# A change to a kernel

A Trainium2 kernel in raw Bass. Each change is traced through the code before it is run; then its result is given, and at the end why.

## The inputs

From the reference program:

~~~python
D_MODEL = 1024
BATCH = 1
SEQ = 256
DEPTH = 2
DN_ALPHA = (2.0 * DEPTH) ** 0.25
DN_BETA = (8.0 * DEPTH) ** -0.25
LN_EPS = 1e-5
NEG_INF = -1e30
D_FF = 256 * ((8 * D_MODEL // 3 + 255) // 256)
MACARON_WEIGHT = 0.5
CONV_CH = D_MODEL
CONV_WIDTH = 31
SSM_D_INNER = D_MODEL
SSM_HEAD_DIM = 64
SSM_HEADS = SSM_D_INNER // SSM_HEAD_DIM
SSM_GROUPS = 4
SSM_HEADS_PER_GROUP = SSM_HEADS // SSM_GROUPS
SSM_STATE = 128
SSM_CONV_WIDTH = 4
SSM_CHUNK = 256
SSM_CONV_DIM = SSM_D_INNER + 2 * SSM_GROUPS * SSM_STATE
NSA_HEAD_DIM = 64
NSA_HEADS = D_MODEL // NSA_HEAD_DIM
NSA_KV_HEADS = 4
NSA_GQA = NSA_HEADS // NSA_KV_HEADS
CMP_LEN = 32
CMP_STRIDE = 16
CMP_HIDDEN = 2 * NSA_HEAD_DIM
SEL_BLOCK = 64
N_SELECT = 16
WINDOW = 512
Q_BLOCK = 64
FORCED_SCORE = 1e4
ROPE_THETA = 10000.0
N_BRANCH = 3
A_IN = 2 * CONV_CH
B_IN = 2 * SSM_D_INNER + 2 * SSM_GROUPS * SSM_STATE + SSM_HEADS
C_IN = NSA_HEADS * NSA_HEAD_DIM + 6 * NSA_KV_HEADS * NSA_HEAD_DIM + 3 * NSA_HEADS
def setup_inputs(seed=0):
    out = dict(first_inputs(seed))
    for name, value in second_inputs(seed + 1).items():
        if name != "x":
            out[name + "_2"] = value
    return out
def setup_inputs(seed=0):
    import zlib
    import numpy as np
    out = dict(_drawn_inputs(seed))
    spreads = {}
    factors = {'ada_b': 8.0,
     'conv_a_b': 8.0,
     'norm_a_g': 8.0,
     'norm_a_b': 8.0,
     'ssm_conv_b': 8.0,
     'ssm_a_log': 2.668,
     'ssm_d': 6.433,
     'ssm_norm_w': 8.0,
     'cmp_pe_k': 8.0,
     'cmp_pe_v': 8.0,
     'cmp_k_w1': 8.0,
     'cmp_k_w2': 8.0,
     'cmp_v_w1': 4.925,
     'cmp_v_w2': 4.173,
     'norm_mix_2': 3.054,
     'att_q_norm_2': 8.0,
     'att_k_norm_2': 8.0,
     'att_sinks_2': 61.792,
     'm_head_norm_2': 7.019}
    for name, (base, spread) in spreads.items():
        noise = np.random.default_rng([zlib.crc32(name.encode()), seed]).standard_normal(out[name].shape)
        drawn = base * np.exp(spread * noise) if base else spread * noise
        out[name] = __import__('jax').numpy.asarray(drawn.astype(out[name].dtype))
    for name, factor in factors.items():
        out[name] = (out[name] * factor).astype(out[name].dtype)
    return out
~~~

## The kernel

This version passes the check below. Parts that the changes do not touch are left out, as marked.

~~~python
from contextlib import ExitStack
import numpy as np
import concourse.bass as bass
from concourse import mybir
F32 = mybir.dt.float32
F32R = mybir.dt.float32r
BF16 = mybir.dt.bfloat16
ALU = mybir.AluOpType
ACT = mybir.ActivationFunctionType
AX = mybir.AxisListType.X
P = 128
S = 256
D = 1024
ND = D // P
DEPTH = 2
RING = 9
HIGH = 3
FF = 2816
NF = FF // P
FF2 = 4096
NF2 = FF2 // P
# ... lines 22 to 59 left out
E_OUT = E_BR + 8
E_FFN = E_OUT + 8
# ... lines 62 to 78 left out
    at, out = 0, {}
# ... lines 80 to 88 left out
CON = offsets([("ident", 128), ("mean", 128), ("ones", 128), ("neg", 128), ("tri", 384), ("eps", 1), ("eps2", 1),
# ... lines 90 to 96 left out
    con = np.zeros((P, CON["all"]), f)
# ... lines 98 to 149 left out
    return con, con1, con2
class Modulation:
# ... lines 152 to 158 stand in the diff
        return l * 6 + 2 + 3 * q + it
class Stream:
    def __init__(self, per_layer, landed, done, base=0):
        self.n, self.landed, self.done, self.base = per_layer, landed, done, base
# ... lines 163 to 166 left out
    def landed_value(self, l, i, rounds=0):
        return 16 * ((self.first(l) + i) // RING + 1 + rounds)
    def done_value(self, l, i, rounds=0):
# ... lines 170 to 176 stand in the diff
    cs=2, csr=2, cmx=2, cex=2, cp=2, ct=2, ptc=2, sc=16, nmx=16, ex=16, pr=16, tr=16, ptt=16, oc=4)
# ... lines 178 to 184 stand in the diff
    return (DEPTH * SIGNALS1[name] if name in SHARED else 0) + l * SIGNALS2[name] + k
class Buffers:
    pass
def memory(nc, ctx):
    def sb(name, n, dt=F32):
        return ctx.enter_context(nc.sbuf_tensor(name, [P, n], dt))
    def typed_twice(name, n):
        with nc.sbuf_tensor(name, [P, n], F32) as whole:
            pass
        return whole, sb(name + "_parts", n, F32R)
    m = Buffers()
    def tiles(a, n):
# ... lines 197 to 220 stand in the diff
    gr = sb("gr", 512)
    vb = sb("vb", 1024)
    small = sb("small", 512)
    sg = sb("sg", 1024)
    st = sb("st", 512)
    m.con = sb("con", CON["all"])
# ... lines 227 to 232 left out
    m.raw = sb("raw", 24)
    m.raw_moved = sb("raw_moved", 16)
    m.zero = sb("zero", 512, BF16)
    m.eb, m.pt = eb, pt
    m.ada = [buf[:, k * 1024:(k + 1) * 1024] for buf, n in ((xc, 4), (z, 2), (qr, 2)) for k in range(n)]
    m.ada_acc = eb[:, 0:1024]
# ... lines 239 to 252 stand in the diff
    m.yb = tiles(xp[:, 2048:4096], ND)
    m.xc = tiles(xc[:], NXB)
    m.pcmp = cmp_[:, 0:1024].rearrange("p (a h n) -> p a h n", a=2, h=16)
    m.ptc = cmp_[:, 1024:2048].rearrange("p (g t) -> p g t", g=4)
# ... lines 257 to 273 left out
    m.nmx = small[:, 436:444].rearrange("p (b r) -> p b r", b=2)
    m.sums = small[:, 444:452].rearrange("p (b r) -> p b r", b=2)
    m.fac = small[:, 452:460].rearrange("p (b r) -> p b r", b=2)
# ... lines 277 to 283 stand in the diff
    m.gate_b_raw = [(kraw, sg)[n // 4][:, (n % 4) * S:(n % 4 + 1) * S] for n in range(8)]
    m.gate_b_halves = [tiles(kraw[:], 4), tiles(sg[:], 4)]
    m.gate_b = tiles(xc[:, 2048:4096], ND)
# ... lines 287 to 292 left out
    m.mm = pt[:, 768:1536].rearrange("p (b t) -> p b t", b=2)
    m.e = eb[:].rearrange("p (b r k) -> p b r k", b=2, r=4)
    m.ptt = pt[:].rearrange("p (b k r q) -> p b k r q", b=4, k=2, r=4)
# ... lines 296 to 307 left out
    m.att = tiles(z[:, 0:1024], 4)
    m.hm = tiles(z[:, 1024:2048], 4)
    m.rt = small[:, 0:8].rearrange("p (a h) -> p a h", a=2)
    m.qkm = xc[:, 2048:2816].rearrange("p (b t) -> p b t", b=2)
# ... lines 312 to 318 stand in the diff
    at = ((m.first + i) % RING) * 1024
    return m.ring[:, at:at + 1024]
def chunk_tile(m, i, k, a=0, b=P):
    return chunk_of(m, i)[:, k * P + a:k * P + b]
def high_of(m, i):
    at = ((m.first + i) % HIGH) * 1024
    return m.high[:, at:at + 1024]
def low_of(m, i):
    at = ((m.first + i) % RING) * 1024
    return m.low[:, at:at + 1024]
def product3(mm, out, m, i, k, xh, xl, start, stop, cols=(0, P), **kw):
    a, b = k * P + cols[0], k * P + cols[1]
    hi, lo = high_of(m, i)[:, a:b], low_of(m, i)[:, a:b]
# ... lines 332 to 337 stand in the diff
    mm(out, xh, hi, start=start, stop=False)
    mm(out, xl, hi, start=False, stop=False)
    return mm(out, xh, lo, start=False, stop=stop)
def two(ps, bank, a=0, n=256):
    return ps[:, bank, a:a + 2 * n].rearrange("p (n t) -> p n t", n=2)
def stream_weights(sp, m, source, stream):
    def load(c, it=0):
        src = source[bass.ds(c + it * RING, 1)].rearrange("a p n -> (a p) n")
        slot = stream.slot(0, c)
        sp.wait_ge(stream.done, stream.done_value(0, c - RING, it))
        sp.dma_start(m.ring[:, slot * 1024:(slot + 1) * 1024], src).then_inc(stream.landed[slot], 16)
    whole = DEPTH * stream.n // RING
# ... lines 350 to 357 left out
        last = mm(m.ps[:, 7, j:j + 1], m.ada_acc[:, j * P:(j + 1) * P], m.con_of("ones", 1), start=True, stop=True)
# ... lines 359 to 368 left out
        last = nc.tensor.transpose(m.ps[:, 3, a * P:(a + 1) * P], m.ada_rows[:, a * P:(a + 1) * P], m.con_of("ident"))
    return last
def tensor1(nc, t, m, sem, stream, ada):
    ps, con = m.ps, m.con_of
    landed, done = stream.landed, stream.done
    mm = nc.tensor.matmul
    def layer(l):
        m.first = stream.first(l)
        at = lambda name, k: l * SIGNALS1[name] + k
        landed_at = lambda i, rounds=0: stream.landed_value(l, i, rounds)
        done_at = lambda i, rounds=0: stream.done_value(l, i, rounds)
        c1 = lambda name, n=P, at=0: m.conb[:, CON1[name] + at:CON1[name] + at + n]
        def low_made(i):
            if i < C_CK:
                t.wait_ge(sem["lo_g"], at("lo_g", NF + mix1(i) + 1))
# ... lines 384 to 395 left out
        def layer_norm(at, src, sq, mu_bank, var_bank, resid_k):
            accumulate_ones(mu_bank, src, resid_k[0], resid_k[1], con("mean")).then_inc(sem["mu"], 1)
# ... lines 398 to 400 left out
        def ffn(q, cb):
            if q == 1:
# ... lines 403 to 421 stand in the diff
            def down(i, f, fk, last=False):
                t.wait_ge(sem["lo_g"], at("lo_g", q * (NF + FRONT) + fk + 1))
                t.wait_ge(sem["hidlo"], at("hidlo", q * NF + fk + 1))
                for n in range(ND):
                    x = product3(mm, ps[:, n // 2, (n % 2) * S:(n % 2 + 1) * S], m, i, n, m.hidhi[:, f % 3],
                                 m.hidlo[:, f % 3], start=False, stop=last, skip_group_check=True)
                    if last and n in (1, 3, 5):
                        x.then_inc(sem["pairs"], 1)
                x.then_inc(done, 1)
# ... lines 431 to 442 stand in the diff
        layer_norm((0,), m.h, m.u, 4, 5, ("resid", 0))
        modulation_rows(t, mm, m, ada, ada.group(l, 1))
        unit = lambda j: 4 + j % 4
        j = 0
        for n in range(8):
# ... lines 448 to 451 left out
            if n == 0:
                low_made(C_GLU + 1)
                for k in range(ND):
                    t.wait_ge(sem["ulo"], at("ulo", 8 + k + 1))
# ... lines 456 to 517 left out
                t.wait_ge(sem["gcopy"], at("gcopy", n - 1))
# ... lines 519 to 526 left out
                t.wait_ge(sem["gcopy"], at("gcopy", 8))
# ... lines 528 to 590 left out
        for h in range(4):
            if h == 0:
                t.wait_ge(sem["kcmp"], at("kcmp", 1))
            elif h == 1:
                t.wait_ge(sem["vbc"], at("vbc", 1))
# ... lines 596 to 602 stand in the diff
                last = nc.tensor.transpose(ps[:, unit(j), n * P:(n + 1) * P],
                                           m.xc[:, f, (h // 2) * P:(h // 2 + 1) * P], con("ident"))
# ... lines 605 to 607 left out
            t.wait_ge(sem["mm"], at("mm", h + 1))
# ... lines 609 to 613 left out
        for a in range(2):
            t.wait_ge(sem["xdt"], at("xdt", 2 * a + 2))
# ... lines 616 to 622 left out
        t.wait_ge(sem["outm"], at("outm", 4))
        t.wait_ge(sem["xsilu"], at("xsilu", 16))
        t.wait_ge(sem["acsc"], at("acsc", 1))
        def inner(g):
            B, C = m.xc[:, 8 + g], m.xc[:, 12 + g]
# ... lines 628 to 635 stand in the diff
        decay(0)
        j += 1
        for h in range(16):
# ... lines 639 to 643 left out
            if h < 15:
                if r == 0:
                    if g == 0:
                        t.wait_ge(sem["csr"], at("csr", 2))
                    else:
                        t.wait_ge(sem["outm"], at("outm", 4 + g))
                elif r == 1:
                    t.wait_ge(sem["cbm"], at("cbm", g + 1))
                elif r == 2:
                    if g == 0:
                        t.wait_ge(sem["arg"], at("arg", 1))
                    else:
                        t.wait_ge(sem["gcopy"], at("gcopy", 8 + 2 * g))
                else:
                    t.wait_ge(sem["gcopy"], at("gcopy", 9 + 2 * g))
# ... lines 659 to 678 left out
                        t.wait_ge(sem["gcopy"], at("gcopy", 15))
# ... lines 680 to 694 left out
                t.wait_ge(sem["ex"], at("ex", i - 1))
# ... lines 696 to 700 left out
            last.then_inc(sem["sc"], 1)
        def turn(i):
            a = (i // 2) % 2
            t.wait_ge(sem["pr"], at("pr", i + 1))
            if i >= 1:
                t.wait_ge(sem["ptt"], at("ptt", i))
# ... lines 707 to 710 left out
            last.then_inc(sem["tr"], 1)
        def values(i2):
# ... lines 713 to 716 left out
                    t.wait_ge(sem["oc"], at("oc", g))
                for i in range(2):
                    mm(o[:, i], m.vb[:, g, i], m.ptc[:, g], start=i == 0, stop=False, skip_group_check=True)
            t.wait_ge(sem["ptt"], at("ptt", 2 * i2 + 2))
            for b in range(2):
                for k in range(a + 1):
                    for par in range(2):
                        last = mm(o[64 * par:64 * par + 64, :, a * P:(a + 1) * P],
                                  m.vt[:, b, k, g * 64:(g + 1) * 64],
                                  m.ptt[:, (2 * i2 + b) % 4, k, 2 * par:2 * par + 2], start=False, stop=a == 1 and b == 1 and k == 1,
                                  skip_group_check=True)
            last.then_inc(sem["pv"], 1)
# ... lines 729 to 741 left out
        t.wait_ge(sem["outm"], at("outm", 8))
        t.wait_ge(sem["gcopy"], at("gcopy", 16))
# ... lines 744 to 754 left out
                t.wait_ge(sem["gcopy"], at("gcopy", 17))
                gate_product(2, 1)
                t.wait_ge(sem["ysil"], at("ysil", 8))
                t.wait_ge(sem["gcopy"], at("gcopy", 18))
            elif i % 2 == 0 and i <= 10:
                t.wait_ge(sem["outm"], at("outm", 8 + i // 2))
# ... lines 761 to 763 left out
                    t.wait_ge(sem["gcopy"], at("gcopy", 19 + i // 2))
                else:
                    t.wait_ge(sem["outm"], at("outm", 8 + i // 2))
# ... lines 767 to 770 left out
                t.wait_ge(sem["ex"], at("ex", 15))
                t.wait_ge(sem["oc"], at("oc", 3))
# ... lines 773 to 778 left out
        t.wait_ge(sem["ex"], at("ex", 16))
# ... lines 780 to 782 left out
        t.wait_ge(sem["oc"], at("oc", 4))
# ... lines 784 to 787 left out
            t.wait_ge(sem["outm"], at("outm", 13 + n))
            out_product(C_PC + n, ps[:, unit(j), 0:S], m.oT)
            j += 1
        t.wait_ge(sem["outm"], at("outm", 24))
        for n in range(8):
            if n >= 4:
                t.wait_ge(sem["resid"], at("resid", 5 + n))
# ... lines 795 to 811 left out
def scalar1(nc, a, m, sem, stream, ada, par_source, aside, con_source, con_b, next_hi):
    ps, con = m.ps, m.con_of
    landed, done = stream.landed, stream.done
    act = nc.scalar.activation
    def layer(l):
        m.first = stream.first(l)
        at = lambda name, k: l * SIGNALS1[name] + k
        landed_at = lambda i, rounds=0: stream.landed_value(l, i, rounds)
        done_at = lambda i, rounds=0: stream.done_value(l, i, rounds)
        par = lambda name, at=0, n=1: m.par[:, PAR1[name] + at:PAR1[name] + at + n]
        bank = lambda j: 4 + j % 4
        def high(i, rounds=0):
            made = next_hi if i >= N1 and l == DEPTH - 1 else sem["hi"]
            act(high_of(m, i), chunk_of(m, i), ACT.Copy).then_inc(made, 1)
# ... lines 826 to 829 left out
        def high_u(i, dst):
            for n in range(ND):
                a.wait_ge(sem["umod"], at("umod", 8 * i + n + 1))
                act(dst[:, n], m.u[:, n], ACT.Identity, bias=m.entry[:, 32 * i + 8 + n:32 * i + 9 + n])\
                    .then_inc(sem["uhi"], 1)
        def whole_h(i):
            for n in range(ND):
                a.wait_ge(sem["whole"], at("whole", 8 * i + n + 1))
                last = act(m.h[:, n], m.h[:, n], ACT.Identity, bias=m.entry[:, 32 * i + 24 + n:32 * i + 25 + n])
            last.then_inc(sem["based"], 1)
        def later_high(i, rounds=0):
            a.wait_ge(landed[stream.slot(l, i)], landed_at(i, rounds))
            a.wait_ge(done, done_at(i - HIGH, rounds))
# ... lines 843 to 862 stand in the diff
            whole_h(2 * q)
            with a.Fori(0, 3) as it:
                for j in range(6):
# ... lines 866 to 872 stand in the diff
        def squares(k, src, dst, signal, k0, var_bank, park=False):
            for n in range(ND):
                a.wait_ge(sem[signal], at(signal, k0 + n + 1))
                act(dst[:, n], src[:, n], ACT.Square).then_inc(sem["sq"], 1)
            if park:
                a.dma_start(aside, src).then_inc(sem["aside"], 16)
# ... lines 879 to 886 left out
        for n in range(8):
            later_high(C_GLU + 2 * n + 3)
            a.wait_ge(done, done_at(C_GLU + 2 * n + 1))
# ... lines 890 to 921 left out
        for b, dst in enumerate((m.kc, m.vc)):
# ... lines 923 to 932 left out
            a.wait_ge(sem["cent"], at("cent", 8 + n + 1))
# ... lines 934 to 955 left out
        for n in range(NXB):
            if n % 2 == 0:
                a.wait_ge(done, done_at(C_GA + n // 2))
                act(m.gate_a[:, n // 2], ps[:, 2 + n // 2 % 2, 0:S], ACT.Copy).then_inc(sem["gcopy"], 1)
# ... lines 960 to 962 left out
            act(m.xc[:, n], m.xc[:, n], ACT.Silu).then_inc(sem["xsilu"], 1)
        j += 12
        a.wait_ge(done, done_at(C_CV + 1))
# ... lines 966 to 972 left out
        act(m.kcr, ps[:, bank(j), 0:60], ACT.Copy).then_inc(sem["kcr"], 1)
        j += 3
        act(m.gate_a[:], m.gate_a[:], ACT.Sigmoid).then_inc(sem["outsg"], 1)
        j += 4
        for n in range(2):
            later_high(gate_b(n))
# ... lines 979 to 985 stand in the diff
            a.wait_ge(sem["arg"], at("arg", h + 1))
# ... lines 987 to 991 left out
        def high_after(i, before):
            a.wait_ge(landed[stream.slot(l, i)], landed_at(i))
            a.wait_ge(done, done_at(before))
# ... lines 995 to 1009 left out
                    ACT.Copy).then_inc(sem["gcopy"], 1)
# ... lines 1011 to 1024 left out
        last.then_inc(sem["outsg"], 1)
# ... lines 1026 to 1029 left out
            a.wait_ge(sem["nmx"], at("nmx", i + 1))
            if i >= 2:
                a.wait_ge(sem["tr"], at("tr", i - 1))
# ... lines 1033 to 1035 left out
            last.then_inc(sem["ex"], 1)
        def turned(i):
            k = (i // 2) % 2
            a.wait_ge(sem["tr"], at("tr", i + 1))
            if i >= 4:
                a.wait_ge(sem["pv"], at("pv", (i - 4) // 2 + 1))
            act(m.ptt[:, i % 4, 0:k + 1].rearrange("p k r q -> p k (r q)"), ps[:, 2:3 + k, :], ACT.Copy)\
                .then_inc(sem["ptt"], 1)
        def heads_out(g):
            a.wait_ge(sem["pv"], at("pv", 2 * g + 2))
            act(m.oT[:, 2 * g:2 * g + 2], two(ps, 0), ACT.Copy).then_inc(sem["oc"], 1)
        def keep_gate(n, bank_):
            a.wait_ge(done, done_at(gate_c(n)))
            act(m.gate_c[:, n], ps[:, bank_, 0:S], ACT.Copy).then_inc(sem["gcopy"], 1)
# ... lines 1050 to 1062 left out
                    a.dma_start(m.h, aside).then_inc(sem["back"], 16)
# ... lines 1064 to 1068 left out
        act(m.gate_c[:], m.gate_c[:], ACT.Sigmoid).then_inc(sem["outsg"], 1)
# ... lines 1070 to 1088 left out
        last = nc.vector.tensor_scalar(m.ada_acc, m.ada[k], c, None, ALU.mult)
    else:
        last = nc.vector.scalar_tensor_tensor(m.ada_acc, m.ada[k], c, m.ada_acc, ALU.mult, ALU.add)
# ... lines 1092 to 1095 left out
def keep_columns(nc, v, m, ada, s):
    v.wait_ge(ada.columns, s + 1)
# ... lines 1098 to 1104 stand in the diff
    e = lambda k: m.entry[:, 32 * i + 8 * k:32 * i + 8 * k + 8]
    sc1 = m.sc1[:, 8 * i:8 * i + 8]
# ... lines 1107 to 1115 left out
def vector1(nc, v, m, sem, stream, ada, squared):
    ps, con = m.ps, m.con_of
    landed, done = stream.landed, stream.done
    tt, ts, stt = nc.vector.tensor_tensor, nc.vector.tensor_scalar, nc.vector.scalar_tensor_tensor
    def layer(l):
        m.first = stream.first(l)
        at = lambda name, k: l * SIGNALS1[name] + k
        landed_at = lambda i, rounds=0: stream.landed_value(l, i, rounds)
        done_at = lambda i, rounds=0: stream.done_value(l, i, rounds)
        par = lambda name, at=0, n=1: m.par[:, PAR1[name] + at:PAR1[name] + at + n]
        c1 = lambda name, n=P, at=0: m.conb[:, CON1[name] + at:CON1[name] + at + n]
        bank = lambda j: 4 + j % 4
        HIGHS = 3 * NF + MIX1
        def low(i, count):
            v.wait_ge(sem["hi"], at("hi", count))
            tt(low_of(m, i), chunk_of(m, i), high_of(m, i), ALU.subtract).then_inc(sem["lo"], 1)
# ... lines 1132 to 1145 left out
            v.wait_ge(sem["uhi"], at("uhi", 8 * i + n + 1))
            hi = (m.uhi if i == 1 else m.uhi_ffn)[:, n]
            stt(m.ulo[:, n], m.u[:, n], m.entry[:, 32 * i + 8 + n:32 * i + 9 + n], hi, ALU.add, ALU.subtract)\
                .then_inc(sem["ulo"], 1)
# ... lines 1150 to 1152 left out
                    .then_inc(sem["whole"], 1)
        def residual(k0, i, place, ready, lows):
            v.wait_ge(sem["based"], at("based", i + 1))
            for n in range(ND):
                ready(n)
                lows(n)
                stt(m.h[:, n], place(n), gate(i, n), m.h[:, n], ALU.mult, ALU.add).then_inc(sem["resid"], 1)
        def centre(k, src, bank_, k0, dst=None):
            v.wait_ge(sem["mu"], at("mu", k + 1))
            for n in range(ND):
                tt((src if dst is None else dst)[:, n], src[:, n], ps[:, bank_, 0:S], ALU.subtract).then_inc(sem["cent"], 1)
# ... lines 1164 to 1167 left out
        def norm(at, bank_, dst=None):
            centre(at[0], m.h, bank_, 0, dst)
            inverse_root(at[1], m.rs_h[:])
        def low_mix(i):
            v.wait_ge(sem["hi"], at("hi", 3 * NF + mix1(i) + 1))
            tt(low_of(m, i), chunk_of(m, i), high_of(m, i), ALU.subtract).then_inc(sem["lo_m"], 1)
        def first_low(q, c):
# ... lines 1175 to 1188 stand in the diff
            low(cb + 5, HIGHS * q + 6)
            whole_h(2 * q)
# ... lines 1191 to 1198 stand in the diff
                        add_modulation(nc, v, m, ada, ada.group(l, 2 * q, it), ada.summed_group(l, q, it), 2 * j + 1)
                    low(i + 5, HIGHS * q + 3 * fk + 6)
# ... lines 1201 to 1211 stand in the diff
            def ready(n):
                if n in (0, 2, 4):
                    v.wait_ge(sem["pairs"], at("pairs", 3 * q + n // 2 + 1))
                elif n == 6:
                    v.wait_ge(done, done_at(cb + 65))
# ... lines 1217 to 1228 left out
        def keep_mixed():
            v.wait_ge(ada.mixed, l + 1)
# ... lines 1231 to 1234 left out
        def mix_group(it, k, bank_):
            g = ada.group(l, 1, it)
            tile = (m.ada, m.ada_late)[it - 1][k]
            sums = ps[:, bank_:bank_ + 2, :]
# ... lines 1239 to 1269 left out
        def conv(dst, src, w, b, taps, lo, bank_, signal, beside=lambda k: None):
            sums = lambda n: ps[:, bank_ + (n - lo) // 2, (n - lo) % 2 * S:(n - lo) % 2 * S + S]
# ... lines 1272 to 1282 left out
        v.wait_ge(sem["aside"], at("aside", 16))
# ... lines 1284 to 1310 left out
        def both(t, n=2, k=S):
# ... lines 1312 to 1346 left out
        def add_branch(branch, n, y, chunk):
            g = (m.gate_b, m.gate_c)[branch - 1][:, n]
            if n == 0:
                v.wait_ge(sem["outsg"], at("outsg", 1 + branch))
            v.wait_ge(done, done_at(chunk))
            tt(g, y, g, ALU.mult)
            v.drain()
            tt(m.merged[:, n], m.merged[:, n], g, ALU.add).then_inc(sem["outm"], 1)
        def first_branch(n, chunk, b):
            v.wait_ge(done, done_at(chunk))
            tt(m.merged[:, n], ps[:, b, 0:S], m.gate_a[:, n], ALU.mult).then_inc(sem["outm"], 1)
        v.wait_ge(sem["outsg"], at("outsg", 1))
        for n in range(4):
            first_branch(n, C_PA + n, n)
        v.wait_ge(sem["dtt"], at("dtt", 1))
# ... lines 1362 to 1367 stand in the diff
            a, o = h // 2, h % 2
            dt = m.dtt[:, 16 * a + 8 * o:16 * a + 8 * o + 8].rearrange("p (h d) -> p h d", d=1).to_broadcast([P, 8, 64])
            tt(m.xdt[:, a, 512 * o:512 * o + 512].rearrange("p (h d) -> p h d", h=8),
               ps[:, bank(j), :].rearrange("p (h d) -> p h d", h=8), dt, ALU.mult).then_inc(sem["xdt"], 1)
# ... lines 1372 to 1382 left out
        def masked(g):
            v.wait_ge(sem["cb"], at("cb", g + 1))
# ... lines 1385 to 1390 left out
            v.wait_ge(sem["bc"], at("bc", h + 1))
# ... lines 1392 to 1435 left out
            tt(m.mm[:, h % 2], m.ee[:, h % 2], m.cbm[:, g % 2], ALU.mult).then_inc(sem["mm"], 1)
# ... lines 1437 to 1461 left out
            v.wait_ge(sem["sc"], at("sc", i + 1))
# ... lines 1463 to 1466 left out
            nc.vector.tensor_reduce(m.nmx[:, i % 2], s, AX, ALU.max, negate=True).then_inc(sem["nmx"], 1)
# ... lines 1468 to 1470 left out
            v.wait_ge(sem["ex"], at("ex", i + 1))
# ... lines 1472 to 1480 left out
            last.then_inc(sem["pr"], 1)
# ... lines 1482 to 1497 left out
        v.wait_ge(sem["back"], at("back", 16))
# ... lines 1499 to 1520 left out
        stt(m.h[:, n], m.h[:, n], m.ln_last[:, n:n + 1], m.rs_h[:], ALU.mult, ALU.mult).then_inc(sem["whole"], 1)
# ... lines 1522 to 1524 left out
def gpsimd1(nc, g, m, sem, stream, ada, ada_source):
# ... lines 1526 to 1536 left out
    def layer(l):
        m.first = stream.first(l)
        at = lambda name, k: l * SIGNALS1[name] + k
        def low(i):
            g.wait_ge(sem["hi"], at("hi", 3 * NF + mix1(i) + 1))
            nc.gpsimd.tensor_tensor(low_of(m, i), chunk_of(m, i), high_of(m, i), ALU.subtract)\
                .then_inc(sem["lo_g"], 1)
# ... lines 1544 to 1591 left out
def log1p(nc, v, y, z, z2, out, p):
    tt, ts, stt = nc.vector.tensor_tensor, nc.vector.tensor_scalar, nc.vector.scalar_tensor_tensor
# ... lines 1594 to 1610 left out
def tensor2(nc, t, m, sem, stream, pairs, con_b):
    ps, con = m.ps, m.con_of
    landed, done = stream.landed, stream.done
    mm = nc.tensor.matmul
    def layer(l):
        m.first = stream.first(l)
        at = lambda name, k: at2(l, name, k)
        landed_at = lambda i, rounds=0: stream.landed_value(l, i, rounds)
        done_at = lambda i, rounds=0: stream.done_value(l, i, rounds)
        c2 = lambda name, n=P, at=0: m.conb[:, CON2[name] + at:CON2[name] + at + n]
        unit = lambda j: 4 + j % 4
# ... lines 1622 to 1647 left out
            t.wait_ge(sem["ulo"], at("ulo", k + 1))
# ... lines 1649 to 1717 left out
                t.wait_ge(sem["ex"], at("ex", i - 1))
# ... lines 1719 to 1722 left out
            last.then_inc(sem["sc"], 1)
        def turn(i):
            t.wait_ge(sem["pr"], at("pr", i + 1))
            if i >= 1:
                t.wait_ge(sem["ptt"], at("ptt", i))
# ... lines 1728 to 1731 left out
            last.then_inc(sem["tr"], 1)
        def values(i):
            g, a = i // 2, i % 2
            o = ps[:, g, :].rearrange("p (i t) -> p i t", i=2)
            t.wait_ge(sem["ptt"], at("ptt", i + 1))
            for k in range(a + 1):
                for q in range(2):
                    last = mm(o[64 * q:64 * q + 64, :, a * P:(a + 1) * P], m.va[:, k, g * 64:(g + 1) * 64],
                              m.ptt[:, i, k, 2 * q:2 * q + 2], start=a == 0, stop=a == 1 and k == 1,
                              skip_group_check=True)
            last.then_inc(sem["pv"], 1)
# ... lines 1743 to 1829 left out
        t.wait_ge(sem["outm"], at("outm", 8))
# ... lines 1831 to 1841 left out
        for b in range(4):
            mm(ps[:, b, :], m.zero[:, 0:P], m.zero[:], start=True, stop=False, skip_group_check=True)
# ... lines 1844 to 1851 stand in the diff
            t.wait_ge(sem["hidlo"], at("hidlo", fk + 1))
            for n in range(ND):
                x = product3(mm, ps[:, n // 2, (n % 2) * S:(n % 2 + 1) * S], m, i, n, m.hidhi[:, f % 3],
                             m.hidlo[:, f % 3], start=False, stop=last, skip_group_check=True)
                if last and n in (1, 3, 5):
                    x.then_inc(pairs, 1)
            x.then_inc(done, 1)
# ... lines 1859 to 1866 stand in the diff
                up(E_FFN + 1 + 2 * q, 1 + q, 9 * it + 1 + q)
                down(E_FFN + 2 + 2 * q, q, 9 * it + q)
        for f in range(28, NF2):
# ... lines 1870 to 1874 left out
def scalar2(nc, a, m, sem, stream, whole):
# ... lines 1876 to 1878 left out
    def layer(l):
# ... lines 1880 to 1882 left out
        done_at = lambda i, rounds=0: stream.done_value(l, i, rounds)
        par = lambda name, at=0, n=1: m.par2[:, l * PAR2["all"] + PAR2[name] + at:l * PAR2["all"] + PAR2[name] + at + n]
        bank = lambda j: 4 + j % 4
        def high(i):
            act(high_of(m, i), chunk_of(m, i), ACT.Copy).then_inc(sem["hi"], 1)
# ... lines 1888 to 2005 left out
        for h in range(4):
            a.wait_ge(sem["bc"], at("bc", h + 1))
# ... lines 2008 to 2022 left out
        act(m.gate2[:], m.gate2[:], ACT.Sigmoid).then_inc(sem["outsg"], 1)
        for i in range(E_FFN, E_FFN + HIGH):
            a.wait_ge(landed[stream.slot(l, i)], landed_at(i))
# ... lines 2026 to 2043 stand in the diff
            for q in range(9):
# ... lines 2045 to 2051 stand in the diff
                later_high(i)
    for l in range(DEPTH):
        layer(l)
def vector2(nc, v, m, sem, stream, pairs, con_b):
    ps, con = m.ps, m.con_of
    landed, done = stream.landed, stream.done
    tt, ts, stt = nc.vector.tensor_tensor, nc.vector.tensor_scalar, nc.vector.scalar_tensor_tensor
    def layer(l):
# ... lines 2060 to 2062 left out
        done_at = lambda i, rounds=0: stream.done_value(l, i, rounds)
# ... lines 2064 to 2066 left out
        def rms(k, gain, uhi):
# ... lines 2068 to 2070 left out
            for n in range(ND):
                stt(m.u[:, n], m.h[:, n], par(gain, n), m.rs, ALU.mult, ALU.mult).then_inc(sem["umod"], 1)
# ... lines 2073 to 2104 left out
        for n in range(5):
            b = bank(16 + n)
            dst = m.qa[:, n] if n < 4 else m.kda
# ... lines 2108 to 2183 left out
        for b in range(2):
            for q in range(4):
                if b == 0 and q == 0:
                    v.wait_ge(sem["outsg"], at("outsg", 1))
                v.wait_ge(done, done_at(E_BR + 4 * b + q))
# ... lines 2189 to 2195 left out
                last.then_inc(sem["outm"], 1)
                j += 1
        def low(i, count):
            v.wait_ge(sem["hi"], at("hi", MIX2 + count))
            tt(low_of(m, i), chunk_of(m, i), high_of(m, i), ALU.subtract).then_inc(sem["lo"], 1)
        for q in range(4):
            if q in (1, 2):
                low(E_FFN + q - 1, q)
            v.wait_ge(done, done_at(E_OUT + 2 * q + 1))
            tt(m.h[:, 2 * q:2 * q + 2], two(ps, bank(j)), m.h[:, 2 * q:2 * q + 2], ALU.add)\
# ... lines 2206 to 2229 stand in the diff
            else:
                v.wait_ge(done, done_at(E_FFN + 63))
            tt(m.h[:, 2 * q:2 * q + 2], two(ps, q), m.h[:, 2 * q:2 * q + 2], ALU.add).then_inc(sem["xres"], 1)
# ... lines 2233 to 2328 left out
def pack1(i):
    streams, pars = [], []
    for l in range(DEPTH):
# ... lines 2332 to 2348 left out
        mixed = {gate_c(n): gate[2][n:n + 1] for n in range(8)}
# ... lines 2350 to 2384 left out
def pack2(i):
    i = {k[:-2]: v for k, v in i.items() if k.endswith("_2")}
    streams, pars = [], []
    for l in range(DEPTH):
# ... lines 2389 to 2398 left out
        up, down = by_column_tile(i["w_ff1"][l]), by_row_tile(i["w_ff2"][l])
# ... lines 2400 to 2416 left out
def kernel(**inputs):
# ... lines 2418 to 2432 left out
    aside = nc.dram_tensor("h_aside", (P, ND, S), F32, kind="Internal").ap()
# ... lines 2434 to 2436 left out
~~~

## The check

Each version is built for the chip and then run in the instruction-level simulator with its race detector on. The run must end, and the outputs must be finite and agree with the reference within bounds. A version can fail by a data race, a semaphore race, a deadlock, NaN or inf, wrong values, a read of memory that it has not written, or a refusal by the build. The simulator fills memory that was never written with NaN and refuses most reads of bytes that still belong to an earlier tile.

## Change 1, to the kernel above

~~~diff
--- before.py
+++ after.py
@@ -152,7 +152,7 @@
     def __init__(self, sem):
         self.landed = [sem(f"ada_landed{k}") for k in range(ND)]
         self.used, self.summed, self.columns = sem("ada_used"), sem("ada_summed"), sem("ada_columns")
-        self.rows, self.mixed = sem("ada_rows"), sem("ada_mixed")
+        self.rows, self.mixed, self.kept = sem("ada_rows"), sem("ada_mixed"), sem("ada_kept")
     def group(self, l, stage, it=0):
         return l * 9 + 2 + 3 * stage + it
     def summed_group(self, l, q, it):
@@ -170,7 +170,7 @@
         return self.first(l) + i + 1 + RING + rounds * RING
 SIGNALS1 = dict(
     layer_done=1, par=16, umod=24, uhi=24, ulo=24, hi=6 * NF + MIX1, lo=4 * NF, lo_m=MIX1 - FRONT, lo_g=2 * NF + FRONT,
-    aside=16, back=16, whole=24, based=3, pairs=6, silu=2 * NF, hid=2 * NF, hidhi=2 * NF, hidlo=2 * NF, resid=24, mu=4, cent=32,
+    aside=16, back=16, whole=24, based=3, pairs=6, sums=2 * NF, silu=2 * NF, hid=2 * NF, hidhi=2 * NF, hidlo=2 * NF, resid=24, mu=4, cent=32,
     sq=40, var=5, sd=5, sg=8, glu=8, copied=23, aconv=8, xconv=16, xsilu=16, kpe=2, rotp=12, rope=12,
     gelu=1, kc1=1, kcr=1, kc2=1, kcmp=1, vb=1, vbc=1, anrs=8, anorm=8, pv=8, outsg=3, gcopy=24, outm=24, dtexp=1, dtv=1,
     dtt=1, dttc=1, acs=1, acsc=1, xt=4, xdt=4, cb=4, cbm=4, bc=16, ee=16, arg=16, mm=16, yh=16, ysil=8, bnorm=8,
@@ -178,7 +178,7 @@
 SIGNALS2 = dict(
     usq=16, uvar=2, usd=2, copied=11, hsq=4, hvar=9, hsd=9, qn=5, rotp=5, rope=5, dup=1,
     dupc=1, fexp=1, mt=1, rt=1, mtc=1, qk=4, qkm=4, bc=4, me=4, arg=4, ee=4, mm=4, num=4, absd=4, hh=4, hm=4,
-    sc=4, nmx=4, ex=4, pr=4, tr=4, ptt=4, pv=4, oc=2, gcopy=8, outsg=1, outm=8, relu=NF2, hid=NF2, hidhi=NF2, hidlo=NF2, xres=8,
+    sc=4, nmx=4, ex=4, pr=4, tr=4, ptt=4, pv=4, oc=2, gcopy=8, outsg=1, outm=8, hid=NF2, hidhi=NF2, hidlo=NF2, xres=8,
     umod=16, uhi=16, ulo=16, hi=2 * NF2 + MIX2, lo=NF2, lo_g=NF2 + MIX2)
 SHARED = ("umod", "uhi", "ulo", "copied", "arg", "ee", "mm", "sc", "ex", "pr")
 def at2(l, name, k):
@@ -197,24 +197,27 @@
         return a.rearrange("p (n t) -> p n t", n=n)
     m.ring, m.low = typed_twice("ring", RING * 1024)
     m.high = sb("high", HIGH * 1024, F32R)
-    h, hparts = typed_twice("h", ND * S)
-    m.h, m.uhi = tiles(h[:], ND), tiles(hparts[:], ND)
-    u, ulo = typed_twice("u", ND * S)
-    m.u, m.ulo = tiles(u[:], ND), tiles(ulo[:], ND)
+    acts, acts_parts = typed_twice("acts", 4 * ND * S)
+    part = lambda t, n: t[:, n * ND * S:(n + 1) * ND * S]
+    h, hparts = part(acts, 0), part(acts_parts, 0)
+    m.h, m.uhi = tiles(h, ND), tiles(hparts, ND)
+    u, ulo = part(acts, 1), part(acts_parts, 1)
+    m.u, m.ulo = tiles(u, ND), tiles(ulo, ND)
     eb = sb("eb", 2048)
-    cmp_, cmp_parts = typed_twice("cmp", 2048)
+    cmp_, cmp_parts = part(acts, 3), part(acts_parts, 3)
     m.par2 = sb("par2", DEPTH * PAR2["all"])
     m.rs_h = sb("rs_h", S)
     m.entry = sb("entry", 96)
     m.ln_last = sb("ln_last", 16)
     pt, ptr = typed_twice("pt", 4096)
     ap_ = sb("ap", ND * (S + TAPS_A - 1))
-    ac, acr = typed_twice("ac", ND * S)
+    ac, acr = part(acts, 2), part(acts_parts, 2)
+    m.both_ffn = acts_parts[:, ND * S:3 * ND * S].rearrange("p (b n t) -> p n b t", b=2, n=ND)
     xp = sb("xp", NXB * (S + TAPS_B - 1))
     xc = sb("xc", NXB * S)
     z = sb("z", ND * S)
     qr = sb("qr", ND * S)
-    kv = sb("kv", 2048)
+    kv, kvr = typed_twice("kv", 2048)
     kraw = sb("kraw", 1024)
     kr = sb("kr", 2048)
     vt = sb("vt", 1024)
@@ -239,14 +242,14 @@
     m.ada_rows = eb[:, 0:S]
     m.ada_late = m.ada[0:4] + [eb[:, 0:1024], eb[:, 1024:2048]] + m.ada[0:2]
     m.ada_mixed = [cmp_[:, 0:1024], cmp_[:, 1024:2048]]
-    m.uhi_ffn = tiles(acr[:], ND)
+    m.uhi_ffn = tiles(acr, ND)
     m.sq = tiles(eb[:], ND)
     m.silu = tiles(pt[:, 0:768], 3)
     m.hid, m.hidlo = tiles(pt[:, 768:1536], 3), tiles(ptr[:, 768:1536], 3)
     m.hidhi = tiles(ptr[:, 1536:2304], 3)
     m.apad = tiles(ap_[:], ND)
     m.merged = tiles(ap_[:, 0:ND * S], ND)
-    m.ac = tiles(ac[:], ND)
+    m.ac = tiles(ac, ND)
     m.oT = m.ac
     m.xpad = tiles(xp[:], NXB)
     m.xdt = xp[:, 0:2048].rearrange("p (a f) -> p a f", a=2)
@@ -277,7 +280,8 @@
     m.esink = small[:, 460:468].rearrange("p (b r) -> p b r", b=2)
     m.aexp = small[:, 468:469]
     m.dtw = pt[0:16, 0:1280].rearrange("p (k t) -> p k t", k=5)
-    m.decay = kv[0:16, 512:768]
+    m.decay_hi, m.decay_lo = kvr[0:16, 512:768], kvr[0:16, 768:1024]
+    m.ident_r = kvr[0:16, 1024:1040]
     m.cbm = kv[:, 1280:2048].rearrange("p (b t) -> p b t", b=2)
     m.gate_a = tiles(pt[:, 2048:4096], ND)
     m.sq_a = m.gate_a
@@ -312,7 +316,7 @@
     m.em = xc[:, 2816:3328].rearrange("p (b t) -> p b t", b=2)
     m.den = xc[:, 3328:3840].rearrange("p (b t) -> p b t", b=2)
     m.mx = small[:, 8:16].rearrange("p (b r) -> p b r", b=2)
-    m.uhi2 = tiles(cmp_parts[:], ND)
+    m.uhi2 = tiles(cmp_parts, ND)
     m.ps = ctx.enter_context(nc.psum_tensor("ps", [P, 8, 512], F32))
     return m
 def chunk_of(m, i):
@@ -332,6 +336,10 @@
     mm(out, hi, xh, start=start, stop=False, **kw)
     mm(out, hi, xl, start=False, stop=False, **kw)
     return mm(out, lo, xh, start=False, stop=stop, **kw)
+def product2(mm, out, m, i, k, both, xh, start, stop, **kw):
+    a, b = k * P, k * P + P
+    mm(out.rearrange("p (b t) -> p b t", b=2), high_of(m, i)[:, a:b], both, start=start, stop=False, **kw)
+    return mm(out[:, S:2 * S], low_of(m, i)[:, a:b], xh, start=False, stop=stop, **kw)
 def product3_tokens(mm, out, m, i, k, xh, xl, start, stop, cols=(0, P)):
     a, b = k * P + cols[0], k * P + cols[1]
     hi, lo = high_of(m, i)[:, a:b], low_of(m, i)[:, a:b]
@@ -403,19 +411,21 @@
                 t.wait_ge(sem["sd"], at("sd", 4))
             for b in range(4):
                 mm(ps[:, b, :], m.zero[:, 0:P], m.zero[:], start=True, stop=False, skip_group_check=True)
-            def up(i, f, fk):
+            def up(i, f, fk, kept=None):
                 for c in range(2):
                     t.wait_ge(sem["lo"], at("lo", 2 * NF * q + 2 * fk + c + 1))
+                    if c == 1 and kept is not None:
+                        t.wait_ge(ada.kept, kept)
                     for k in range(ND):
-                        last = product3(mm, ps[:, 4 + f % 3, c * S:(c + 1) * S], m, i + c, k, m.uhi_ffn[:, k], m.ulo[:, k],
-                                        start=k == 0, stop=k == ND - 1)
+                        last = product2(mm, ps[:, 4 + 2 * (f % 2) + c, :], m, i + c, k, m.both_ffn[:, k], m.uhi_ffn[:, k],
+                                        start=k == 0, stop=k == ND - 1, skip_group_check=True)
                     last.then_inc(done, 1)
             def up_first(i):
                 t.wait_ge(sem["lo"], at("lo", 2 * NF * q + 2))
                 for k in range(ND):
                     t.wait_ge(sem["ulo"], at("ulo", 16 * q + k + 1))
                     for c in range(2):
-                        last = product3(mm, ps[:, 4 + 2 * c, c * S:(c + 1) * S], m, i + c, k, m.uhi_ffn[:, k], m.ulo[:, k],
+                        last = product2(mm, ps[:, 4 + c, :], m, i + c, k, m.both_ffn[:, k], m.uhi_ffn[:, k],
                                         start=k == 0, stop=k == ND - 1, skip_group_check=True)
                         if k == ND - 1:
                             last.then_inc(done, 1)
@@ -431,12 +441,13 @@
             up_first(cb)
             with t.Fori(0, 3) as it:
                 for j in range(6):
-                    up(cb + 2 + 3 * j, 1 + j, 6 * it + 1 + j)
+                    up(cb + 2 + 3 * j, 1 + j, 6 * it + 1 + j, ada.summed_group(l, q, it) if j == 0 else None)
                     if j == 5:
+                        t.wait_ge(sem["hid"], at("hid", q * NF + 6 * it + 6))
                         column_sums(t, mm, m, ada, ada.summed_group(l, q, it))
                     down(cb + 4 + 3 * j, j, 6 * it + j)
             for f in range(19, NF):
-                up(cb + 3 * f - 1, f, f)
+                up(cb + 3 * f - 1, f, f, ada.summed_group(l, q, 3) if f == 19 else None)
                 down(cb + 3 * f + 1, f - 1, f - 1)
             down(cb + 65, 21, 21, last=True)
         ffn(0, C_FFN0)
@@ -596,7 +607,7 @@
             elif h == 2:
                 t.wait_ge(sem["dttc"], at("dttc", 1))
             else:
-                t.wait_ge(sem["acsc"], at("acsc", 1))
+                t.wait_ge(sem["xdt"], at("xdt", 1))
             t.wait_ge(sem["xsilu"], at("xsilu", 8))
             for n in range(4):
                 f = 4 * (h % 2) + n
@@ -628,8 +639,9 @@
             mm(ps[:, unit(j), 0:256], B[:, 0:P], C, start=True, stop=True)
             mm(ps[:, unit(j), 256:384], B[:, P:S], C[:, P:S], start=True, stop=True).then_inc(sem["cb"], 1)
         def decay(h):
-            mm(ps[:, unit(j), 0:S], m.con[0:16, CON["ident"] + h:CON["ident"] + h + 1].to_broadcast([16, P]),
-               m.decay, start=True, stop=True).then_inc(sem["bc"], 1)
+            row = m.ident_r[:, h:h + 1].to_broadcast([16, P])
+            mm(ps[:, unit(j), 0:S], row, m.decay_hi, start=True, stop=False)
+            mm(ps[:, unit(j), 0:S], row, m.decay_lo, start=False, stop=True).then_inc(sem["bc"], 1)
         t.wait_ge(sem["csr"], at("csr", 1))
         inner(0)
         j += 1
@@ -843,20 +855,20 @@
             high(i)
         def ffn(q, cb):
             high_u(2 * q, m.uhi_ffn)
-            def silu(i, f, rounds=0):
-                a.wait_ge(done, done_at(i, rounds))
-                act(m.silu[:, f % 3], ps[:, 4 + f % 3, 0:S], ACT.Silu).then_inc(sem["silu"], 1)
+            def silu(f, fk):
+                a.wait_ge(sem["sums"], at("sums", q * NF + fk + 1))
+                act(m.silu[:, f % 3], m.silu[:, f % 3], ACT.Silu).then_inc(sem["silu"], 1)
             def hidden_high(f, fk):
                 a.wait_ge(sem["hid"], at("hid", q * NF + fk + 1))
                 act(m.hidhi[:, f % 3], m.hid[:, f % 3], ACT.Copy).then_inc(sem["hidhi"], 1)
             def step(i, f, fk, rounds=0):
-                silu(i, f, rounds)
+                silu(f, fk)
                 later_high(i + 3, rounds)
                 hidden_high(f, fk)
                 later_high(i + 4, rounds)
                 later_high(i + 5, rounds)
             later_high(cb + 3)
-            silu(cb + 1, 0)
+            silu(0, 0)
             later_high(cb + 4)
             hidden_high(0, 0)
             later_high(cb + 5)
@@ -866,7 +878,7 @@
                     step(cb + 3 + 3 * j, 1 + j, 6 * it + 1 + j, it * 2)
             for f in range(19, 21):
                 step(cb + 3 * f, f, f)
-            silu(cb + 63, 21)
+            silu(21, 21)
             hidden_high(21, 21)
             for i in range(cb + 66, cb + 66 + HIGH):
                 later_high(i)
@@ -979,7 +991,8 @@
         j += 1
         a.wait_ge(sem["acs"], at("acs", 1))
         act(m.nacs, ps[:, bank(j), 0:32], ACT.Copy, scale=-1.0)
-        act(m.decay, ps[0:16, bank(j), S:2 * S], ACT.Copy).then_inc(sem["acsc"], 1)
+        act(m.ident_r, m.con[0:16, CON["ident"]:CON["ident"] + 16], ACT.Copy)
+        act(m.decay_hi, ps[0:16, bank(j), S:2 * S], ACT.Copy).then_inc(sem["acsc"], 1)
         j += 5
         s_unit = j + 4
         def decayed(h):
@@ -1098,7 +1111,7 @@
     nc.vector.tensor_copy(m.raw_moved[:], m.raw[:, 8:24])
     v.drain()
     nc.vector.tensor_copy(m.raw[:, 0:16], m.raw_moved[:])
-    nc.vector.tensor_copy(m.raw[:, 16:24], m.ps[:, 7, 0:8])
+    nc.vector.tensor_copy(m.raw[:, 16:24], m.ps[:, 7, 0:8]).then_inc(ada.kept, 1)
     v.drain()
 def affine(nc, v, m, i, g, b):
     tt, ts = nc.vector.tensor_tensor, nc.vector.tensor_scalar
@@ -1175,14 +1188,20 @@
             low((C_FFN0, C_FFN1, N1)[q] + c, (0, HIGHS, SIGNALS1["hi"])[q] + c + 1)
         def ffn(q, cb, keep, next_low):
             enter(2 * q, m.h)
+            def sums(i, f, rounds=0):
+                v.wait_ge(done, done_at(i, rounds))
+                b = 4 + 2 * (f % 2)
+                for c, dst in ((1, m.hid), (0, m.silu)):
+                    last = nc.vector.tensor_reduce(dst[:, f % 3], ps[:, b + c, :].rearrange("p (h t) -> p t h", h=2), AX, ALU.add)
+                last.then_inc(sem["sums"], 1)
             def hidden(f, fk):
                 v.wait_ge(sem["silu"], at("silu", q * NF + fk + 1))
-                b = 6 if isinstance(fk, int) and fk == 0 else 4 + f % 3
-                tt(m.hid[:, f % 3], ps[:, b, S:2 * S], m.silu[:, f % 3], ALU.mult).then_inc(sem["hid"], 1)
+                tt(m.hid[:, f % 3], m.hid[:, f % 3], m.silu[:, f % 3], ALU.mult).then_inc(sem["hid"], 1)
             def hidden_low(f, fk):
                 v.wait_ge(sem["hidhi"], at("hidhi", q * NF + fk + 1))
                 tt(m.hidlo[:, f % 3], m.hid[:, f % 3], m.hidhi[:, f % 3], ALU.subtract)\
                     .then_inc(sem["hidlo"], 1)
+            sums(cb + 1, 0)
             low(cb + 3, HIGHS * q + 4)
             hidden(0, 0)
             hidden_low(0, 0)
@@ -1191,8 +1210,9 @@
             with v.Fori(0, 3) as it:
                 for j in range(6):
                     i, f, fk = cb + 3 + 3 * j, 1 + j, 6 * it + 1 + j
+                    sums(i, f, it * 2)
+                    low(i + 3, HIGHS * q + 3 * fk + 4)
                     hidden(f, fk)
-                    low(i + 3, HIGHS * q + 3 * fk + 4)
                     hidden_low(f, fk)
                     if j < 4:
                         add_modulation(nc, v, m, ada, ada.group(l, 2 * q, it), ada.summed_group(l, q, it), 2 * j)
@@ -1201,11 +1221,13 @@
                     if j == 5:
                         keep_columns(nc, v, m, ada, ada.summed_group(l, q, it))
             for f in range(19, 21):
+                sums(cb + 3 * f, f)
+                low(cb + 3 * f + 3, HIGHS * q + 3 * f + 4)
                 hidden(f, f)
-                low(cb + 3 * f + 3, HIGHS * q + 3 * f + 4)
                 hidden_low(f, f)
                 if f == 19:
                     low(cb + 3 * f + 5, HIGHS * q + 3 * f + 6)
+            sums(cb + 63, 21)
             keep()
             hidden(21, 21)
             hidden_low(21, 21)
@@ -1362,6 +1384,8 @@
         tt(m.mod[:, 48:64], ps[:, bank(j), P:P + 16], par("ada_b", 48, 16), ALU.add)
         nc.vector.tensor_copy(m.dtt, ps[:, bank(j), 0:64]).then_inc(sem["dttc"], 1)
         v.drain()
+        v.wait_ge(sem["acsc"], at("acsc", 1))
+        tt(m.decay_lo, ps[0:16, bank(j + 1), S:2 * S], m.decay_hi, ALU.subtract)
         j += 2
         for h in range(4):
             v.wait_ge(sem["xt"], at("xt", h + 1))
@@ -1844,8 +1868,8 @@
         def up(i, f, fk):
             t.wait_ge(sem["lo"], at("lo", fk + 1))
             for k in range(ND):
-                last = product3(mm, ps[:, 4 + f % 3, 0:S], m, i, k, m.uhi_ffn[:, k], m.ulo[:, k],
-                                start=k == 0, stop=k == ND - 1)
+                last = product2(mm, ps[:, 4 + f % 3, :], m, i, k, m.both_ffn[:, k], m.uhi_ffn[:, k],
+                                start=k == 0, stop=k == ND - 1, skip_group_check=True)
             last.then_inc(done, 1)
         def down(i, f, fk, last=False):
             t.wait_ge(sem["lo_g"], at("lo_g", MIX2 + fk + 1))
@@ -1859,8 +1883,8 @@
         t.wait_ge(sem["lo"], at("lo", 1))
         for k in range(ND):
             t.wait_ge(sem["ulo"], at("ulo", 8 + k + 1))
-            last = product3(mm, ps[:, 4, 0:S], m, E_FFN, k, m.uhi_ffn[:, k], m.ulo[:, k],
-                            start=k == 0, stop=k == ND - 1)
+            last = product2(mm, ps[:, 4, :], m, E_FFN, k, m.both_ffn[:, k], m.uhi_ffn[:, k],
+                            start=k == 0, stop=k == ND - 1, skip_group_check=True)
         last.then_inc(done, 1)
         with t.Fori(0, 3) as it:
             for q in range(9):
@@ -2026,18 +2050,13 @@
             high(i)
         rms(1)
         high_u(1, m.uhi_ffn)
-        def relu(i, f, rounds=0):
-            a.wait_ge(done, done_at(i, rounds))
-            act(m.silu[:, f % 3], ps[:, 4 + f % 3, 0:S], ACT.Relu).then_inc(sem["relu"], 1)
         def hidden_high(f, fk):
             a.wait_ge(sem["hid"], at("hid", fk + 1))
             act(m.hidhi[:, f % 3], m.hid[:, f % 3], ACT.Copy).then_inc(sem["hidhi"], 1)
         def step(i, f, fk, rounds=0):
-            relu(i, f, rounds)
             later_high(i + 3, rounds)
             hidden_high(f, fk)
             later_high(i + 4, rounds)
-        relu(E_FFN, 0)
         later_high(E_FFN + 3)
         hidden_high(0, 0)
         with a.Fori(0, 3) as it:
@@ -2045,7 +2064,6 @@
                 step(E_FFN + 1 + 2 * q, 1 + q, 9 * it + 1 + q, 2 * it)
         for f in range(28, 31):
             step(E_FFN + 2 * f - 1, f, f)
-        relu(E_FFN + 61, 31)
         hidden_high(31, 31)
         if l + 1 < DEPTH:
             for i in range(N2, N2 + HIGH):
@@ -2206,24 +2224,27 @@
                 .then_inc(sem["xres"], 1)
             j += 1
         rms(1, "nffn", m.uhi_ffn)
-        def hidden(f, fk):
-            v.wait_ge(sem["relu"], at("relu", fk + 1))
-            tt(m.hid[:, f % 3], m.silu[:, f % 3], m.silu[:, f % 3], ALU.mult).then_inc(sem["hid"], 1)
+        def hidden(i, f, rounds=0):
+            v.wait_ge(done, done_at(i, rounds))
+            t, b = m.silu[:, f % 3], 4 + f % 3
+            nc.vector.tensor_reduce(t, ps[:, b, :].rearrange("p (h t) -> p t h", h=2), AX, ALU.add)
+            v.drain()
+            stt(m.hid[:, f % 3], t, 0.0, t, ALU.max, ALU.mult).then_inc(sem["hid"], 1)
         def hidden_low(f, fk):
             v.wait_ge(sem["hidhi"], at("hidhi", fk + 1))
             tt(m.hidlo[:, f % 3], m.hid[:, f % 3], m.hidhi[:, f % 3], ALU.subtract)\
                 .then_inc(sem["hidlo"], 1)
-        def step(f, fk):
-            hidden(f, fk)
+        def step(i, f, fk, rounds=0):
+            hidden(i, f, rounds)
             hidden_low(f, fk)
             if not isinstance(fk, int) or fk < 30:
                 low(E_FFN + 2 * f + 3, 2 * fk + 4)
-        step(0, 0)
+        step(E_FFN, 0, 0)
         with v.Fori(0, 3) as it:
             for q in range(9):
-                step(1 + q, 9 * it + 1 + q)
+                step(E_FFN + 1 + 2 * q, 1 + q, 9 * it + 1 + q, 2 * it)
         for f in range(28, NF2):
-            step(f, f)
+            step(E_FFN + 2 * f - 1, f, f)
         for q in range(4):
             if q < 3:
                 v.wait_ge(pairs, DEPTH * SIGNALS1["pairs"] + 3 * l + q + 1)
~~~

### Trace

1. Hunks in order.
- `Modulation` gains `kept`.
- `SIGNALS1` gains `sums=2 * NF`; `SIGNALS2` loses `relu`.
- `memory`: h, u, ac and cmp become parts 0, 1, 2, 3 of one `acts` (8192 floats), `both_ffn` views parts 1 and 2, and `kv` becomes typed twice.
- `decay` becomes `decay_hi`, `decay_lo` and `ident_r`, in kv 512:1040 on 16 partitions.
- `product2` is added.
- Tensor `ffn`: banks 4 + 2*(f%2) + c, a `kept` wait, and a `hid` wait before `column_sums`.
- Tensor SSM: h == 3 waits for `xdt`, and `decay` has two matmuls.
- Scalar: `silu` works in place after `sums`; `ident_r` and `decay_hi` are written.
- Vector: `sums` is added, `hidden` reads SBUF, `low(i + 3)` moves, `decay_lo` is written, and `keep_columns` increments `kept`.
- Second network: `product2` in bank 4 + f%3; relu moves from scalar to vector.

2. Layout. `part(acts_parts, 1)` is `ulo` and part 2 is `acr`, which is `uhi_ffn`. `both_ffn[:, k]` has b=0 at 2048 + 256k (ulo) and b=1 at 4096 + 256k (uhi). Its shape [P, 2, 256] matches `out.rearrange("p (b t) -> p b t", b=2)`, 512 fp32, one bank. Columns 0:256 get hi·ulo and 256:512 get hi·uhi, and the second matmul adds lo·uhi. The two halves sum to the old three products. SBUF does not grow: 4 × 2048 floats were there before, and kv keeps 2048.

3. PSUM bits. With k = 0 the wide matmul has start=True and covers all 512 columns, so the narrow one accumulates. The 0:S half never sees stop=True. Each FFN call passes `skip_group_check=True`, and the skill page on PSUM states that last_mm has no observable effect on hardware. In `up_first` c=0 uses bank 4 and c=1 bank 5, so the interleaved groups do not share a zero region.

4. Can up(f) overwrite a bank that `sums(f-2)` is reading? Tensor order is up(f-1), down(f-2), up(f). down(f-2) waits `hidlo`, which follows `hid`, which follows `sums(f-2)`. For f=3 (banks 6, 7), down(1) comes first. In the loop, fk = 6*it + f keeps f's parity and residue mod 3. f=21 uses banks 6 and 7, after down(19). The order holds.

5. Bank 7 is shared with `column_sums`. At j=5, up(6) uses banks 4 and 5. The last user of bank 7 is up(5), fk = 6*it+5, and `t.wait_ge(sem["hid"], ... 6 * it + 6)` is exactly hid of that one. The next use is f=1, c=1, which waits `kept` ≥ 6l+2+3q+it. After trip it=0 with l=q=0, kept is 3 if two initial groups pass through `keep_columns`, and it=1 needs 3. The f=19 wait needs 5, reached after trip 2. For q=1, it=0 the need is 5, and for l=1 it is 8: both match. The initial calls are in unprinted lines; the numbering `s` with its offset of 2 and the 24-column shift agree with two such calls.

6. Does the `kept` wait close a cycle? At j=5 vector has i=cb+18 and runs `low(i + 5)` = cb+23 before `keep_columns`. That low needs high(cb+23), which waits done of cb+20. Chunk cb+20 is c=0 of the next up, and the wait stands only at c == 1, so tensor issues it first. low(cb+20) was made at f=5. high(cb+22) needs done cb+19, which is down(5), also earlier. The `hid` wait at j=5 needs sums(5), done cb+15, low(cb+18), whose high waits done cb+15, then silu(5). None needs column_sums. No cycle.

7. Indices of `sums`: i=cb+3+3j is c=1 of up(1+j), whose first chunk is cb+2+3j. The tail is cb+57, cb+60, cb+63. Rounds are 2*it, since 18 chunks are two rings of 9. The count per ffn is 1+18+2+1 = 22, so 44 per layer equals 2*NF. First trip: scalar makes high(cb+3) before silu(0), vector sums(0) needs only up_first, and low(cb+3) follows.

8. `sums(f)` writes `m.hid[f%3]` earlier than before, and those bytes are also `hidlo(f-3)`. Could down(f-3) still be reading them? done of up(f) is counted after down(f-3) and down(f-2) on tensor, whose matmuls complete in program order. For f=3, down(0) precedes up(2). `silu[f%3]` was last read by hidden(f-3) on vector. That is ordered.

9. Same-engine read: `hidden(f)` reads hid and silu after waiting on `silu`, which scalar raises only after `sums`. `sums` is attached to the second reduce, and the first reduce is ahead of it in a strict FIFO. This is the semaphore that the skill page on VectorE asks for, so the DRAIN alone is not relied on. The reduce has one PSUM input [P, 256, 2] and an fp32 output of 256: legal.

10. Decay. Vector waits `acsc`, then reads `bank(j + 1)`, where the unit after dtt holds acs; the following `j += 2` agrees. Scalar has finished with that bank, so there is no collision. Tensor's h=3 transposes reuse it (j+5 ≡ j+1 mod 4) and now wait xdt ≥ 1, which follows the decay_lo subtraction in vector order. Is there a deadlock? xdt 1 needs xt 1 from h=0 and acsc; the acs product precedes the transposes, and h=0 to 2 wait only on kcmp, vbc and dttc. It does not close.

11. The decay operands: ident_r holds exact 0/1, and hi plus lo keep nearly all of the value, accumulated start then stop in one bank. `ident_r` is written before the `acsc` increment; `decay_lo` before xdt 1, and tensor passes xdt 2 and 4 before `decay(0)`. All operands start at partition 0. kv 768:1040 is disjoint from cbm at 1280; other tenants of it are in unprinted lines.

12. Second network. `hidden` waits done of E_FFN+1+2q with rounds 2*it, the same chunk the removed relu waited for, and the tail gives E_FFN+55 to +61. The reduce, `v.drain()`, then max(t,0)·t is relu squared. hid[f%3] is overwritten after down(f-3). Bank f%3 was read by hidden(f-3), ahead of down(f-3). low(E_FFN+2f+3) still needs high after done of E_FFN+2f, which is down(f-1). All relu increments and waits are gone together.

13. Entering q=1: bank 1 was the variance bank; tensor waits sd 4, and up_first waits `ulo`, which comes after the norm. Bank 7's mix readers precede resid and the norm as well.

14. Weighing: no fault was found in printed lines. The riskiest new access is up's c=1 write to bank 7 beside `keep_columns`, closed by `t.wait_ge(ada.kept, kept)`. What remains is the initial kept count and kv's other tenants, both unprinted. The forecast is a pass.

Verdict before the run: it passes the check (chance of passing: 80 in 100).

### Result

The version passed the check. It also gave the right result on a Trainium2 chip.

## Why change 1 passed

A near version failed with a data race:

~~~text
RaceCondition: Single-core race (core 0)
READ(pt) without proper synchronization with prior op WRITE(pt) which is DVE instruction #58, but this READ is only synchronized with DVE instructions through #57.
Prior Instruction I-17543 : DVE TensorReduce out=[dt.float32@pt_set+768:[[4096, 128], [1, 256]]] in=[dt.float32@ps_set+2560:[[4096, 128], [1, 256], [256, 2]]] op=AluOpType.add axis=AxisListType.X 
Current Instruction I-17547 : DVE TensorTensor wait:S[a_silu]>=1 out=[dt.float32@pt_set+768:[[4096, 128], [1, 256]]] in=[dt.float32@pt_set+768:[[4096, 128], [1, 256]], dt.float32@pt_set:[[4096, 128], [1, 256]]] op=AluOpType.mult  update:S[a_hid]++1
~~~

From that version to this one:

~~~diff
--- before.py
+++ after.py
@@ -1192,8 +1192,7 @@
                 v.wait_ge(done, done_at(i, rounds))
                 b = 4 + 2 * (f % 2)
-                for c, dst in enumerate((m.silu, m.hid)):
+                for c, dst in ((1, m.hid), (0, m.silu)):
                     last = nc.vector.tensor_reduce(dst[:, f % 3], ps[:, b + c, :].rearrange("p (h t) -> p t h", h=2), AX, ALU.add)
-                    if c == 0:
-                        last.then_inc(sem["sums"], 1)
+                last.then_inc(sem["sums"], 1)
             def hidden(f, fk):
                 v.wait_ge(sem["silu"], at("silu", q * NF + fk + 1))
~~~

The easiest place to break is the hand-over between the two reduces and `hidden`, all on the Vector engine. `hidden` multiplies `m.hid` by `m.silu` in place, and its only wait is `sem["silu"]`. Scalar raises that after waiting on `sums`, so the wait covers just the Vector work that the `sums` increment covers. Here the loop `for c, dst in ((1, m.hid), (0, m.silu))` writes `hid` first, and `last.then_inc(sem["sums"], 1)` sits on the final reduce. One increment therefore stands behind both results.

The near version reduced into `m.silu` first, incremented under `if c == 0:`, and only then reduced into `m.hid`. Its message names that pair: I-17543, a reduce into pt+768 from ps+2560 (bank 5, c=1, f=0), and I-17547, the multiply with `wait:S[a_silu]>=1`, synchronised through #57 where the write is #58. Queue order did not count. The message shows the rule, and the skill page on VectorE states it too: the DRAIN does not make a same-engine read-after-write safe.

The new bank use holds because up(f) follows down(f-2), whose `hidlo` wait lies behind `sums(f-2)`. In bank 7, `column_sums` is fenced by the `hid` wait before it and the `kept` wait after it.

The trace in hindsight. The forecast was right. Step 9 decided it: it found the increment on the second reduce and the `silu` wait behind it, the very point the near version broke.

Step 6 says "None needs column_sums". That is true of the `hid` chain named just before it, but false if it also covers the chunks named earlier in the step: chunk cb+19 is down(5) and cb+20 the next up, both issued after `column_sums` on tensor, so `low(cb+23)` does depend on it. The cycle stays open because the `hid` chain waited on before it ends at cb+15, and the printed `add_modulation` calls precede that low in Vector order.

Step 10 says that h=0 to 2 "wait only on kcmp, vbc and dttc". That is false: the printed `t.wait_ge(sem["xsilu"], at("xsilu", 8))` stands in every turn of that loop. It closes no cycle, because scalar raises `xsilu` in a loop that stands before its `acs` wait and the `acsc` increment.

Steps 5, 10, 11 and 13 rested partly on left-out lines: the initial `kept` count, the unit numbering, kv's other tenants, the variance bank. The pass settles those for the simulator; the chip gave the right result.

To carry over. When one semaphore increment must vouch for several Vector results that a later Vector instruction reads through another engine's signal, check that it is attached to the last of those writes or to a later Vector compute instruction, or stands behind a drain after them; instruction order on the engine does not cover a write issued after it.
